# A change to a kernel

A Trainium2 kernel in raw Bass. Each change is traced through the code before it is run; then its result is given, and at the end why.

## The inputs

From the reference program:

~~~python
D_MODEL = 1024
BATCH = 1
SEQ = 1024
DEPTH = 2
DEC_BATCH = 8
DEC_SEQ = 8
PAST_LEN = 1024
PAGE_SIZE = 128
HEAD_DIM = 64
A_HEADS = 16
A_KV_HEADS = 4
A_GROUP = A_HEADS // A_KV_HEADS
A_WINDOW = 128
A_Q_W = A_HEADS * HEAD_DIM
A_KV_W = A_KV_HEADS * HEAD_DIM
A_QKV_WIDTH = A_Q_W + 2 * A_KV_W
B_SLOTS = 8
B_PATTERNS = ((128, 1), (512, 4), (2048, 16))
B_N_GROUPS = len(B_PATTERNS)
B_HEADS = B_N_GROUPS * B_SLOTS
B_MAX_WINDOW = max(w for w, _ in B_PATTERNS)
D_FF = -(-8 * D_MODEL // (3 * 256)) * 256
N_A_LAYERS = DEPTH // 2
N_B_LAYERS = DEPTH - N_A_LAYERS
BLOCK = 128
EPS = 1e-6
NEG = -1e30
kernel_name = 'yoco_swa_sink_dilated_decode_step'
_drawn_inputs = setup_inputs
def setup_inputs(seed: int = 0) -> dict:
    key = jax.random.key(seed)
    ks = jax.random.split(key, 18)
    wa = min(A_WINDOW, PAST_LEN)
    wb = min(B_MAX_WINDOW, PAST_LEN)
    def nrm(k, shape, scale=1.0):
        return scale * jax.random.normal(k, shape, jnp.float32)
    return {
        'x_prompt': nrm(ks[0], (BATCH, SEQ, D_MODEL)),
        'x_sample': nrm(ks[1], (DEC_BATCH, DEC_SEQ, D_MODEL)),
        'cache_a_k': nrm(ks[2], (N_A_LAYERS, DEC_BATCH, wa, A_KV_HEADS, HEAD_DIM)),
        'cache_a_v': nrm(ks[3], (N_A_LAYERS, DEC_BATCH, wa, A_KV_HEADS, HEAD_DIM)),
        'cache_b_k': nrm(ks[4], (DEC_BATCH, wb, B_SLOTS, HEAD_DIM)),
        'cache_b_v': nrm(ks[5], (DEC_BATCH, wb, B_SLOTS, HEAD_DIM)),
        'g_attn': 1.0 + nrm(ks[6], (DEPTH, D_MODEL), 0.05),
        'g_ffn': 1.0 + nrm(ks[7], (DEPTH, D_MODEL), 0.05),
        'w_qkv_a': nrm(ks[8], (N_A_LAYERS, D_MODEL, A_QKV_WIDTH), D_MODEL ** -0.5),
        'sinks_a': nrm(ks[9], (N_A_LAYERS, A_HEADS), 0.5),
        'w_o_a': nrm(ks[10], (N_A_LAYERS, A_Q_W, D_MODEL), A_Q_W ** -0.5),
        'g_kv': 1.0 + nrm(ks[11], (D_MODEL,), 0.05),
        'w_kv_s': nrm(ks[12], (D_MODEL, 2 * B_SLOTS * HEAD_DIM), D_MODEL ** -0.5),
        'w_q_b': nrm(ks[13], (N_B_LAYERS, D_MODEL, B_HEADS * HEAD_DIM), D_MODEL ** -0.5),
        'w_o_b': nrm(ks[14], (N_B_LAYERS, B_SLOTS * HEAD_DIM, D_MODEL), (B_SLOTS * HEAD_DIM) ** -0.5),
        'w_gate_up': nrm(ks[15], (DEPTH, D_MODEL, 2 * D_FF), D_MODEL ** -0.5),
        'w_down': nrm(ks[16], (DEPTH, D_FF, D_MODEL), D_FF ** -0.5),
        'g_final': 1.0 + nrm(ks[17], (D_MODEL,), 0.05),
    }
def setup_inputs(seed=0):
    import zlib
    import numpy as np
    out = dict(_drawn_inputs(seed))
    spreads = {}
    factors = {}
    for name, (base, spread) in spreads.items():
        noise = np.random.default_rng([zlib.crc32(name.encode()), seed]).standard_normal(out[name].shape)
        drawn = base * np.exp(spread * noise) if base else spread * noise
        out[name] = __import__('jax').numpy.asarray(drawn.astype(out[name].dtype))
    for name, factor in factors.items():
        out[name] = (out[name] * factor).astype(out[name].dtype)
    return out
~~~

## The kernel

This version passes the check below. Parts that the changes do not touch are left out, as marked.

~~~python
import numpy as np
import concourse.bass as bass
from concourse import mybir
from concourse.alu_op_type import AluOpType as ALU
F32 = mybir.dt.float32
F32R = mybir.dt.float32r
ACT = mybir.ActivationFunctionType
P = 128
DM = 1024
SEQ = 1024
NEWB, NEWT = 8, 8
NEW = NEWB * NEWT
TOK = SEQ + NEW
KT = DM // P
# ... lines 15 to 29 left out
HALF = TOK // 2
CHK = HALF // 2
# ... lines 32 to 59 left out
        at = self.order.index(name) + 1
# ... lines 61 to 133 left out
def program(nc, t):
    from contextlib import ExitStack
    ctx = ExitStack()
    with ctx:
        base = [16512]
        def at(name, shape, off, dt=F32):
            return nc.alloc_sbuf_tensor_at(name, shape, dt, offset=off)
# ... lines 141 to 145 left out
        XT = at("XT", [P, KT * TOK], take(KT * W4))
# ... lines 147 to 161 left out
        EPSB = at("EPSB", [P, 1], take(4))
        SM = at("SM", [P, 96], take(384))
        R = base[0]
        assert R + 80640 <= 229344, R
        H4 = 4 * HALF
        o_slots = (o_wh, o_wl, o_wh + 4096, o_wl + 4096)
        SLH = [at(f"SLH{q}", [P, HP * P], o_slots[q], F32R) for q in range(4)]
        SLL = [at(f"SLL{q}", [P, HP * P], o_slots[q] + 4 * HP * P, F32R) for q in range(4)]
        ROWS = [at(f"ROW{r}", [P, KT * P], o) for r, o in enumerate((o_raw, o_raw + 4096, R + 69632, R + 52224))]
        XS = at("XS", [P, HP * P], R + 73728)
        o_xt = 16512
        o_hid = [R + 60928] + [o_xt + 2 * W4 * s for s in (3, 0, 1, 2)]
        GS = [at(f"GS{q}", [P, TOK], o_hid[q]) for q in range(5)]
        US = [at(f"US{q}", [P, TOK], o_hid[q] + W4) for q in range(5)]
        def home_parts(h):
            kind, i = h
            if kind == "X":
                return o_xh + H4 * i, o_xl + H4 * i
            at0 = R + W4 * i if kind == "R" else R + 60928 + W4 * i
            return at0, at0 + H4
        HOMES = [("X", i) for i in range(16)] + [("R", i) for i in range(12)] + [("S", i) for i in range(2)]
        BH = {h: at(f"BH_{h[0]}{h[1]}", [P, HALF], home_parts(h)[0], F32R) for h in HOMES}
        BL = {h: at(f"BL_{h[0]}{h[1]}", [P, HALF], home_parts(h)[1], F32R) for h in HOMES}
        BF = {h: at(f"BF_{h[0]}{h[1]}", [P, HALF], home_parts(h)[1]) for h in HOMES}
        TH = {f"{name}{kk}": BH[h] for (name, kk), h in PIECE_HOME.items()}
        TL = {f"{name}{kk}": BL[h] for (name, kk), h in PIECE_HOME.items()}
        TF = {f"{name}{kk}": BF[h] for (name, kk), h in PIECE_HOME.items()}
        PLAINS = [dict(TF), dict(TF)]
        for kk in range(HP - 1):
# ... lines 191 to 196 stand in the diff
        SQS = at("SQS", [P, MT * P], R + 76032)
        SQ1 = at("SQ1", [P, 2, TOK], R + 52224)
        def square_home(norm, k, j):
            if norm in (2, 4):
                return SQ[:, k % 2, :] if k else SQS[:, 0:TOK]
            return (SQ1 if norm else SQ)[:, j, :]
        QA = at("QA", [P, 2, SEQ], R)
        KA = at("KA", [P, 2 * TOK], R + 8192)
        VA = at("VA", [P, MT, 256], R + 16896)
        TABA = at("TABA", [P, 16, 256], R + 26112)
        QNA = at("QNA", [P, 8, NEW], R + 42496)
        QNS = at("QNS", [P, 2, NEWB, 32], R + 44544)
        SA = at("SA", [P, 6, 2, 260], R + 46592)
        PA = [at("PA0", [P, 2, 512], R + 59072), at("PA1", [P, 2, 512], R)]
        SB = at("SB", [P, 3, 1024], o_wh)
        PT = at("PT", [P, 2, 512], o_wh + 12288)
        WHV = at("WHV", [P, 2, KT * P], R + 42496, F32R)
        WLV = at("WLV", [P, 2, KT * P], R + 50688, F32R)
        KCA = at("KCA", [P, NEWB, 2, P], R + 26112)
        VCA = at("VCA", [P, NEWB, 256], R + 63168)
        PSA = at("PSA", [P, NEWB, 192], R + 46592)
        PTA = at("PTA", [P, NEWB, P], R + 59072)
        PTN = at("PTN", [P, NEWB, P], R + 34304)
        TSA = at("TSA", [P, P + 120], R + 76032)
        QB = at("QB", [P, 12 * TOK], R)
        QBR = at("QBR", [P, 12 * TOK], R, F32R)
        KB = at("KB", [P, 4 * SEQ], R + 52224)
        KNB = at("KNB", [P, 4, NEW], R + 68608)
        VNB = at("VNB", [P, 512], R + 69632)
        VST = at("VST", [P, MT, 512], R)
        WH2 = at("WH2", [P, 2, KT * P], R + 18432, F32R)
        WL2 = at("WL2", [P, 2, KT * P], R + 26624, F32R)
        VG = [at("VG0", [P, 8, 512], o_xh), at("VG1", [P, 8, 512], o_xh + 16384)]
        KP = [at("KP4", [P, 4 * SEQ], o_xl), at("KP16", [P, 4 * SEQ], o_xl + 16384)]
        TAB = [at("TAB1", [P, 8, 256], o_raw), at("TAB4", [P, 8, 256], R + 71680), at("TAB16", [P, 8, P], o_raw)]
        ST = at("ST", [P, NG, 8, 16], o_xh + 32768)
        CM = at("CM", [P, 2, 8, 16], R + 71680)
        CW = at("CW", [P, NG, 8, 8], R + 72704)
        CS = at("CS", [P, NG, 8, 8], R + 73472)
        CB = at("CB", [P, 2, 512], o_xh + 28672)
        CT = [at("CT0", [P, 8, 8], R + 74240), at("CT1", [P, 8, 8], R + 74496)]
        TSB = at("TSB", [P, R16 + R4 + R1], R + 74752)
        KEY_HOMES, VALUE_HOMES = (R + 52224, o_xl), (o_xh + 16384, o_xh, o_wh + 4096)
        KC = [at(f"KC{b}", [P, 4, KEPT], KEY_HOMES[b % 2]) for b in range(NEWB)]
        VC = [at(f"VC{b}", [P, 6, 512], VALUE_HOMES[b % 3]) for b in range(NEWB)]
        SQN = [at("SQN0", [P, NG, 4, 32], o_xl + 32768), at("SQN1", [P, NG, 4, 32], o_xl + 12288)]
        TSW = at("TSW", [P, NG, 120], o_xl + 13824)
        OS = at("OS", [P, P], o_xl + 15264)
        PSB = at("PSB", [P, 2, SCOLS], o_xl + 16384)
        PTS = at("PTS", [P, 7, P], o_xl + 27136)
        PS = ctx.enter_context(nc.psum_tensor("PS", [P, 8, 512], F32))
        names = """raw0 raw1 wh wl slab free0 free1 vps vev_act vev_dve const gain pad
            sq sqs sums std rb xh xn xfree silu yg yt yout tsq tadd tcol tstd trst trow scaled
            part gev gu_u gr gm ht hs rev xsp hst0 hst1 bl0 bl1 bl2 bh bq row0 row1 row2 row3 ws gwh gwl th tl ta tf
            qev a_free a_score a_ttr a_exp a_rl a_norm a_tr a_pev0 a_pev1 a_pv a_out ohi olo
            score ttr exp tr pev0 pev1 pv oev stats cm0 cm1 c_d c_x c_op coef c_b c_t c_mul c_add c_hi c_lo
# ... lines 253 to 259 stand in the diff
        ds = bass.ds
        hid = [nc.dram_tensor(f"hid{l}", (PAIRS, E7, P, HALF), F32, kind="Internal").ap() for l in range(2)]
        xsp = [nc.dram_tensor(f"xsp{l}", (KT, P, TOK), F32, kind="Internal").ap() for l in range(2)]
        def bank_parts(j):
            return ((PS[:, 3 * j:3 * j + 2, 0:384], 0, 768), (PS[:, 3 * j + 2:3 * j + 3, 0:CH[2][1]], 768, CH[2][1]))
        def like(ap, j_cols):
            return ap.rearrange("p (c n) -> p c n", c=2 if j_cols == 768 else 1)
        def loop(eng, lo, hi, body):
            if hi - lo == 1:
                body(lo)
            elif hi > lo:
                with eng.Fori(lo, hi, 1) as i:
                    body(i)
        def groups_done(eng, name):
            for j in range(2):
                eng.wait_ge(S[f"free{j}"], PLAN.groups[name] + PLAN.count[name] // 2)
        def keys_of(b):
            w = t["bk_in"]
            w = w[b] if isinstance(b, int) else w[ds(b, 1)].rearrange("b f k -> (b f) k")
            return w.rearrange("(c p) k -> p c k", p=P)[:, :, 0:KEPT]
        def values_of(b):
            w = t["bv_in"]
            w = w[b] if isinstance(b, int) else w[ds(b, 1)].rearrange("b k d -> (b k) d")
            return w.rearrange("(c p) d -> p c d", p=P)[:, 0:6]
        def copies(sp, c):
            sp.dma_start(t["bkS"][c], t["bk_in"][c, :, NEWT:PAST]).then_inc(S["copies"], 16)
            sp.dma_start(t["bvS"][c], t["bv_in"][c, NEWT:PAST, :]).then_inc(S["copies"], 16)
            if c == 0:
                sp.dma_start(t["akS"], t["ak_in"][:, :, NEWT:P]).then_inc(S["copies"], 16)
                sp.dma_start(t["avS"], t["av_in"][:, NEWT:P, :]).then_inc(S["copies"], 16)
# ... lines 290 to 314 left out
        def store_q(n, j, r):
            at = q_at(n // 4, n % 4)
            q = QB[:, at * TOK:at * TOK + SEQ].rearrange("p (r i) -> p r i", r=r)
            for c, w in ((0, 384), (1, 384), (2, 256)):
                src = PS[:, 3 * j + c, 0:w].rearrange("p (i r) -> p r i", r=r)
                rb = RB[:, 384 * c:384 * c + w].rearrange("p (i r) -> p r i", r=r)
                nc.vector.tensor_tensor(q[:, :, 384 * c // r:(384 * c + w) // r], src, rb, ALU.mult)
            nc.vector.tensor_tensor(QB[:, at * TOK + SEQ:(at + 1) * TOK], PS[:, 3 * j + 2, 256:320], RB[:, SEQ:TOK], ALU.mult).then_inc(S[f"free{j}"], 1)
# ... lines 323 to 338 left out
        def v_phase(eng, s, which, dst, is_act):
            for m in range(0 if is_act else 1, MT, 2):
# ... lines 341 to 346 left out
                else:
                    nc.vector.tensor_scalar(dst(m), PS[:, v_bank(which, m), 0:256], RST[:, m:m + 1], None, ALU.mult).then_inc(S["vev_dve"], 1)
# ... lines 349 to 363 left out
        def half(ap, h):
            return ap[:, h * HALF:(h + 1) * HALF]
        def pieced(ap):
            return ap.rearrange("p (c n) -> p c n", c=2)
        ACC = (0, 6, 2, 4)
        ROW_BANKS = (6, 7, 0)
        def acc(a):
            return PS[:, ACC[a]:ACC[a] + 2, 0:CHK]
        def x_half(k, h):
            return XT[:, k * TOK + h * HALF:k * TOK + (h + 1) * HALF]
# ... lines 374 to 386 left out
        def _(sp):
# ... lines 388 to 403 left out
            for k in range(2):
                sp.dma_start(XT[:, k * TOK:(k + 1) * TOK], t["xT"][k]).then_inc(xin[k], 16)
            for j in range(2):
                sp.dma_start(RAW[:, j, part_k:], t["w_kA"][j][:, part_k:]).then_inc(S[f"raw{j}"], 16)
            for k in range(2, KT):
                sp.dma_start(XT[:, k * TOK:(k + 1) * TOK], t["xT"][k]).then_inc(xin[k], 16)
# ... lines 410 to 423 left out
            for k in range(KT):
                sp.wait_ge(S["ohi"], k + 1)
                sp.wait_ge(S["olo"], k + 1)
                sp.dma_start(XT[:, k * TOK:(k + 1) * TOK], t["xT"][k]).then_inc(xin[k], 16)
# ... lines 428 to 451 left out
            def spill(l, m):
                sp.wait_ge(S[f"free{m % 2}"], PLAN.groups[("oA", "oB")[l]] + m // 2 + 1)
                sp.dma_start(xsp[l][m], XT[:, m * TOK:(m + 1) * TOK]).then_inc(S["xsp"], 16)
# ... lines 455 to 457 left out
            def back(l, mm, kp):
                sp.wait_ge(S["xsp"], 16 * KT * (l + 1))
                all_stored(l, kp)
                for m in (2 * mm, 2 * mm + 1):
                    sp.dma_start(XT[:, m * TOK:(m + 1) * TOK], xsp[l][m]).then_inc(xin[m], 16)
            def store(l, f):
# ... lines 464 to 466 left out
                if f % 2 == 0:
# ... lines 468 to 470 left out
                    sp.dma_start(hid[l][kp, 0], half(U, 0)).then_inc(S[q], 16)
                    sp.wait_ge(S["hs"], 4 * (PAIRS * l + kp) + 1)
                    sp.dma_start(hid[l][kp, 4], half(G, 0)).then_inc(S[q], 16)
                    return
                sp.wait_ge(S["ht"], 2 * F + 2)
                for e, h in ((1, 0), (5, 1)):
                    sp.dma_start(hid[l][kp, e], half(U, h)).then_inc(S[q], 16)
                sp.wait_ge(S["hs"], 4 * (PAIRS * l + kp) + 3)
                for e, h in ((3, 0), (2, 1)):
                    sp.dma_start(hid[l][kp, e], half(G, h)).then_inc(S[q], 16)
                sp.wait_ge(S["hs"], 4 * (PAIRS * l + kp) + 4)
                sp.dma_start(hid[l][kp, 6], half(GS[hidden_slot(f - 1)], 1)).then_inc(S[q], 16)
# ... lines 483 to 495 left out
            def ffn_in(l):
# ... lines 497 to 501 left out
                for n in range(2, FT):
                    rows(l, n)
                    store(l, n - 2)
                    if n in (5, 9, 13, 17):
                        copies(sp, 4 * l + n // 4 - 1)
# ... lines 507 to 568 left out
            sp.wait_ge(S["rows_out"], 80)
            keys_in(0)
            sp.wait_ge(S["exp"], 64)
            u1 = t["u"][1].rearrange("(h p b) d -> h p b d", h=2, b=4)
            for h in range(2):
                sp.dma_start(u1[h][:, :, 0:16], ST[:, 1].rearrange("p (b h) d -> p h b d", h=2)[:, h]).then_inc(S["stats"], 16)
            sp.wait_ge(S["score"], C2)
            sp.wait_ge(S["pv"], C2)
            values_in(0)
            keys_in(1)
            sp.wait_ge(S["ttr"], 64)
            sp.dma_start(TSB[:], t["tabSB"]).then_inc(S["tsb"], 16)
            sp.dma_start(TSW[:], t["tabSW"]).then_inc(S["tsb"], 16)
            sp.wait_ge(S["stats"], 32)
            sp.dma_start(CM[:, 0], t["u"][1].rearrange("(b p) d -> p b d", p=P)[:, :, 0:16]).then_inc(S["cm0"], 16)
            sp.wait_ge(S["exp"], 96)
            u2 = t["u"][2].rearrange("(i k r) d -> r i k d", k=8, r=2)
            for r in range(2):
                sp.dma_start(u2[r][:, :, 0:16], ST[64 * r:64 * r + 64, 2]).then_inc(S["stats"], 16)
            sp.wait_ge(S["stats"], 64)
            sp.dma_start(CM[:, 1], t["u"][2].rearrange("(b p) d -> p b d", p=P)[:, :, 0:16]).then_inc(S["cm1"], 16)
            sp.wait_ge(S["tr"], 2 * C3)
            sp.wait_ge(S["pv"], C3)
            values_in(1)
            for b in range(2, NEWB):
                sp.wait_ge(S["sb_s"], b - 1)
                keys_in(b)
                if b > 2:
                    sp.wait_ge(S["sb_pv"], b - 2)
                values_in(b)
            slabs("oB", t["w_oB"])
# ... lines 600 to 606 stand in the diff
            sp.wait_ge(S["copies"], 16 * 18)
            sp.wait_ge(S["rows_out"], 16 * 5)
        @block.gpsimd
        def _(pool):
            nc.gpsimd.memset(EPSB[:], EPS).then_inc(S["pad"], 1)
            nc.gpsimd.memset(SQS[:, TOK:], 0.0).then_inc(S["pad"], 1)
            nc.gpsimd.memset(ONES[:], 1.0).then_inc(S["pad"], 1)
            pool.wait_ge(S["gain"], 16)
            def scale(name, gain, lo=0, hi=None):
                s0, n = PLAN.first[name], PLAN.count[name]
                def pair(i):
                    for j in range(2):
                        s = s0 + 2 * i + j
                        pool.wait_ge(S[f"raw{j}"], 16 * raw_count(s, j))
                        w = RAW[:, j, :].rearrange("p (k n) -> p k n", k=KT)
                        g = GAIN[:, gain * KT:(gain + 1) * KT].unsqueeze(2).to_broadcast([P, KT, P])
                        nc.gpsimd.tensor_tensor(w, w, g, ALU.mult).then_inc(S["scaled"], 1)
                loop(pool, lo, n // 2 if hi is None else hi, pair)
            def scale_keys(j, lo):
                w = RAW[:, j, lo * P:(lo + 4) * P].rearrange("p (k n) -> p k n", k=4)
                g = GAIN[:, lo:lo + 4].unsqueeze(2).to_broadcast([P, 4, P])
                nc.gpsimd.tensor_tensor(w, w, g, ALU.mult).then_inc(S["scaled"], 1)
            for j in range(2):
                pool.wait_ge(S[f"ka{j}"], 16)
                scale_keys(j, 0)
            for j in range(2):
                pool.wait_ge(S[f"raw{j}"], 16)
                scale_keys(j, 4)
            scale("vA", 0)
            scale("qA", 0, 0, 1)
            def scale_one(name, x, gain):
# ... lines 638 to 640 left out
                g = GAIN[:, gain * KT:(gain + 1) * KT].unsqueeze(2).to_broadcast([P, KT, P])
                nc.gpsimd.tensor_tensor(w, w, g, ALU.mult).then_inc(S["scaled"], 1)
            groups_done(pool, "kA")
            ka = KA[:].rearrange("p (a n) -> p a n", a=2)
            pool.dma_start(t["akT"], ka[:, :, SEQ - P:TOK]).then_inc(S["rows_out"], 16)
            pool.wait_ge(S["vev_act"], 5)
            pool.wait_ge(S["vev_dve"], 4)
            pool.dma_start(t["avN"][0:P], VA[:, 7, :]).then_inc(S["rows_out"], 16)
            pool.dma_start(t["avN"][P:P + NEW], VA[0:NEW, 8, :]).then_inc(S["rows_out"], 16)
            for x in (2, 3):
                scale_one("qA", x, 0)
            def weigh(U):
# ... lines 653 to 655 left out
                nc.gpsimd.tensor_tensor(p, p, SM[:, 24 + 2 * b:26 + 2 * b].unsqueeze(2).to_broadcast([P, 2, w]),
                                        ALU.mult).then_inc(S["a_norm"], 1)
# ... lines 658 to 666 left out
            pool.dma_start(t["bkT"], KB[:]).then_inc(S["rows_out"], 16)
            pool.dma_start(t["bkN"], KNB[:]).then_inc(S["rows_out"], 16)
# ... lines 669 to 702 left out
                x = PSB[:, b % 2, :]
                pool.wait_ge(S["sb_exp"], b + 1)
                nc.gpsimd.tensor_tensor(x[:, 256:512], x[:, 256:512], x[:, R16:R16 + 256], ALU.add).then_inc(S["sb_add"], 1)
                new = R16 + R4 + R1
                nc.gpsimd.tensor_tensor(x[:, new:new + NEW], x[:, new:new + NEW], x[:, new + NEW:new + 2 * NEW], ALU.add).then_inc(S["sb_add"], 1)
                pool.wait_ge(S["sb_add"], 5 * b + 1)
                nc.gpsimd.tensor_tensor(x[:, 448:512], x[:, 448:512], x[:, R16 + R4:R16 + R4 + 64], ALU.add).then_inc(S["sb_add"], 1)
                nc.gpsimd.tensor_tensor(x[:, 960:1024], x[:, 960:1024], x[:, R16 + R4 + 64:R16 + R4 + R1], ALU.add).then_inc(S["sb_add"], 1)
                pool.wait_ge(S["sb_add"], 5 * b + 2)
                nc.gpsimd.tensor_tensor(x[:, new:new + NEW], x[:, new:new + NEW], x[:, new + 2 * NEW:new + 3 * NEW], ALU.add).then_inc(S["sb_add"], 1)
            sample(0)
            pool.wait_ge(S["sb_stage"], 2)
            pool.wait_ge(S["score"], C2)
            nc.gpsimd.memset(SQN[1][:], 0.0).then_inc(S["sb_zero"], 1)
            pool.wait_ge(S["sb_zero"], 2)
            sample(1)
            pool.wait_ge(S["sb_stage"], 4)
            sample(2)
            pool.wait_ge(S["sb_stage"], 6)
            pattern_sums(0)
            pattern_sums(1)
            pool.wait_ge(S["sb_add"], 10)
            for b in range(NEWB):
                if b + 3 < NEWB:
                    sample(b + 3)
                pool.wait_ge(S["sb_stage"], 2 * min(b + 4, NEWB))
                for n in pieces(b):
                    add(n // 2, n % 2)
                    pool.wait_ge(S["c_add"], 2 * n + 2)
# ... lines 732 to 737 stand in the diff
                s, nk = PLAN.first[name] + x, PLAN.depth[name]
                if after is not None and not (isinstance(s, int) and s < 2):
                    act.wait_ge(S["slab"], s + 1 - after)
                if name[0] == "o":
                    act.wait_ge(S[f"raw{j}"], 16 * raw_count(s, j))
                else:
                    act.wait_ge(S["scaled"], 2 + PLAN.scaled[name] + x + 1)
                nc.scalar.copy(to[:, j, 0:nk * P], RAW[:, j, 0:nk * P]).then_inc(S["wh"], 1)
            def t_phase(name, evac, prefetch=True, turn=None):
                s0, n = PLAN.first[name], PLAN.count[name]
                def pair(i, last=False):
                    for j in range(2):
                        if not last:
                            split_hi(name, 2 * i + j + 2, j)
                        elif turn is not None:
                            split_hi(PLAN.next(name), j, j, turn, 4)
                        elif prefetch and PLAN.next(name) and not (j and name == "oA"):
                            split_hi(PLAN.next(name), j, j)
                        if evac:
                            evac(i, j, s0 + 2 * i + j)
                loop(act, 0, n // 2 - 1, pair)
                pair(n // 2 - 1, True)
            def start(name):
                for j in range(2):
                    split_hi(name, j, j)
            def squares(norm, k, j):
                q = KT * norm + k
                if k >= 2 + (norm in (2, 4)):
                    act.wait_ge(S["sqs"], q - 1)
                nc.scalar.activation(square_home(norm, k, j), XT[:, ds(k * TOK, TOK)], ACT.Square).then_inc(S["sq"], 1)
            def high(k):
                nc.scalar.copy(XH[:, ds(k * TOK, TOK)], XT[:, ds(k * TOK, TOK)]).then_inc(S["xh"], 1)
# ... lines 770 to 777 left out
            def key_weights(j, lo):
                h = slice(lo * P, (lo + 4) * P)
                if lo == 0:
                    act.wait_ge(S["scaled"], j + 1)
                    nc.scalar.copy(WH[:, j, h], RAW[:, j, h]).then_inc(S["kwh"], 1)
                else:
                    act.wait_ge(S["scaled"], 2 + j + 1)
                    nc.scalar.copy(WH[:, j, h], RAW[:, j, h]).then_inc(S["wh"], 1)
# ... lines 786 to 818 left out
            def probs_a(p):
# ... lines 820 to 822 left out
                nc.scalar.copy(PA[set_a(p)][:, 1, :], PS[:, bank_a(2 * p + 1), :]).then_inc(S["a_pev1"], 1)
            def out_a(n):
                act.wait_ge(S["a_pv"], 2 * n + 2)
                at = (n // 2) * TOK + 512 * (n % 2)
                nc.scalar.copy(XT[:, at:at + 512], PS[:, 6 + n % 2, :]).then_inc(S["a_out"], 1)
            def out_hi(k):
# ... lines 829 to 833 left out
                nc.scalar.copy(XH[:, k * TOK:k * TOK + SEQ], XT[:, k * TOK:k * TOK + SEQ]).then_inc(S["ohi"], 1)
# ... lines 835 to 855 left out
            for q in range(2):
                act.wait_ge(S["sa_tr"], q + 1)
                nc.scalar.copy(PTA[:, 4 * q:4 * q + 4, :], PS[:, (2, 5)[q], :].rearrange("p (b n) -> p b n", b=4)).then_inc(S["sa_evA"], 1)
            for a in range(2):
                act.wait_ge(S["sa_pv"], a + 1)
                for kk in range(2):
                    src = PS[64 * kk:64 * kk + 64, (2, 5)[a], :].rearrange("p (b k g i) -> p k g b i", b=8, k=2, g=4)[:, kk]
                    dst = XH[64 * kk:64 * kk + 64, 0:KT * TOK].rearrange("p (k n) -> p k n", k=KT)[:, 4 * a:4 * a + 4, SEQ:TOK]
                    nc.scalar.copy(dst.rearrange("p g (b i) -> p g b i", b=8), src).then_inc(S["sa_out"], 1)
            def by_gain(k, a=0, w=TOK):
                x = XT[:, k * TOK + a:k * TOK + a + w]
                nc.scalar.activation(x, x, ACT.Copy, scale=GAIN[:, 5 * KT + k:5 * KT + k + 1]).then_inc(S["yg"], 1)
# ... lines 868 to 874 left out
            def sum_hi(l, name, kk):
# ... lines 876 to 878 left out
                nc.scalar.copy(TH[f"{name}{kk}"][:], PLAINS[l][f"{name}{kk}"][:]).then_inc(S["th"], 1)
            def prepare(l, y):
# ... lines 881 to 906 left out
                nc.scalar.copy(tiles_of(SLH[slot_of(y)], w), src).then_inc(S["gwh"], 1)
            def operand_hi(l, i):
                h = OPERANDS[i][3]
                act.wait_ge(*operand_ready(l, i))
                nc.scalar.copy(BH[h][:], BF[h][:]).then_inc(S["bh"], 1)
# ... lines 912 to 914 left out
            def operands_first(m):
                if m == 1:
                    act.wait_ge(S["rows_out"], 48)
# ... lines 918 to 985 left out
            def first_copy(l, f):
# ... lines 987 to 993 left out
                nc.scalar.copy(pieced(half(US[hidden_slot(f)], 0)), acc(0)).then_inc(S["gu_u"], 1)
            def silu(l, f, h):
                act.wait_ge(S["gr"], 2 * (FT * l + f) + h + 1)
                g = half(GS[hidden_slot(f)], h)
# ... lines 998 to 1003 left out
            def factor_rows(l):
                for c, (a, w) in enumerate(CH):
                    act.wait_ge(S["trow"], 3 * l + c + 1)
                    nc.scalar.copy(RBF[:, a:a + w], PS[:, ROW_BANKS[c], 0:w]).then_inc(S["rb"], 1)
# ... lines 1008 to 1053 left out
            def down(l, n):
# ... lines 1055 to 1066 left out
                nc.scalar.copy(pieced(UB[0][:]), acc(0)).then_inc(S["gu_u"], 1)
# ... lines 1068 to 1114 left out
            t_phase("kB", None, turn=WH2)
# ... lines 1116 to 1133 left out
            def probs_b(c):
# ... lines 1135 to 1137 left out
                nc.scalar.copy(PT[:, 1, :], PS[:, 3, :]).then_inc(S["pev1"], 1)
# ... lines 1139 to 1153 left out
            def sample_keys(b):
# ... lines 1155 to 1157 left out
                nc.scalar.copy(PTS[:, 0:4, :], PS[:, 5, :].rearrange("p (c n) -> p c n", c=4)).then_inc(S["sb_evA"], 1)
                act.wait_ge(S["sb_tr"], 2 * b + 2)
                nc.scalar.copy(PTS[:, 4:6, :], PS[:, 6, 0:256].rearrange("p (c n) -> p c n", c=2)).then_inc(S["sb_evA"], 1)
                nc.scalar.copy(PTS[0:64, 6, :], PS[0:64, 6, 256:384]).then_inc(S["sb_evA"], 1)
# ... lines 1162 to 1167 left out
            def sample_out(b):
                act.wait_ge(S["sb_otr"], b + 1)
                for kk in range(2):
                    src = PS[64 * kk:64 * kk + 64, 7, P:2 * P].rearrange("p (a n) -> p a n", a=4)[:, :, 8 * kk:8 * kk + 8]
                    dst = outputs(QBR, 1)[64 * kk:64 * kk + 64, :, SEQ + b * NEWT:SEQ + (b + 1) * NEWT]
                    nc.scalar.copy(dst, src).then_inc(S["sb_oh"], 1)
            def merge_spread(p, h, g):
# ... lines 1175 to 1178 left out
                c = CW[:, g, 4 * h:4 * h + 4, 2 * p:2 * p + 2].unsqueeze(3).to_broadcast([P, 4, 2, HD])
                nc.scalar.copy(CB[:, n % 2, :].rearrange("p (b k d) -> p b k d", b=4, k=2), c).then_inc(S["c_b"], 1)
            def merge_hi(p):
                act.wait_ge(S["c_add"], 4 * p + 4)
                nc.scalar.copy(outputs(QBR, 1)[:, p, 0:SEQ], outputs(QB, 0)[:, p, 0:SEQ]).then_inc(S["c_hi"], 1)
# ... lines 1184 to 1191 left out
            for b in range(NEWB):
# ... lines 1193 to 1206 left out
                    merge_hi(b // 2)
                if b == NEWB - 2:
                    act.wait_ge(S["sb_pv"], NEWB - 2)
                    act.wait_ge(S["rows_out"], 80)
                    start("oB")
            output_tiles(1, "oB", 3)
            ffn(1)
            def last_square(m, h, step):
                tile_final(1, NB - 1, step)
                if m == 6 and h == 0:
                    act.wait_ge(S["sqs"], 5 * KT - 3)
                if m == 7 and h == 1:
                    act.wait_ge(S["sqs"], 5 * KT - 2)
                nc.scalar.activation(half(SQ[:, m % 2, :], h), x_half(m, h), ACT.Square).then_inc(S["tsq"], 1)
            def last_root(h):
                act.wait_ge(S["tcol"], 4 - h)
                std = STD[:, 6 * h:6 * h + 6].rearrange("p (c m) -> p c m", c=2)
                col = PS[:, 7 - h, 0:6].rearrange("p (c m) -> p c m", c=2)
                nc.scalar.activation(std[:, :, 0:2], col[:, :, 0:2], ACT.Sqrt, bias=EPSB[:], scale=1.0 / DM)
                nc.scalar.activation(std[0:16, :, 2:3], col[0:16, :, 2:3], ACT.Sqrt, bias=EPSB[0:16],
                                     scale=1.0 / DM).then_inc(S["tstd"], 1)
            last_square(6, 0, 2)
            last_square(7, 1, 8)
            last_square(6, 1, 9)
            act.wait_ge(S["tsq"], 3)
            by_gain(6)
            by_gain(7, HALF, HALF)
            last_square(7, 0, 10)
            last_root(1)
# ... lines 1236 to 1241 stand in the diff
                dve.wait_ge(S["wh"], s + 1)
                nc.vector.tensor_tensor(lo[:, j, 0:nk * P], RAW[:, j, 0:nk * P], hi[:, j, 0:nk * P].bitcast(F32),
                                        ALU.subtract).then_inc(S["wl"], 1)
            def t_phase(name, evac, prefetch=True, peel=False, turn=None):
                s0, n, nk = PLAN.first[name], PLAN.count[name], PLAN.depth[name]
                def pair(i, last=False):
                    for j in range(2):
                        s = s0 + 2 * i + j
                        if not last:
                            split_lo(s + 2, j, nk)
                        elif turn is not None:
                            split_lo(s + 2, j, nk, *turn)
                        elif prefetch and PLAN.next_depth(name) and not (j and name == "oA"):
                            split_lo(s + 2, j, PLAN.next_depth(name))
                        if evac:
                            evac(i, j, s)
                if peel:
                    pair(0)
                loop(dve, int(peel), n // 2 - 1, pair)
                pair(n // 2 - 1, True)
            def start(name):
                for j in range(2):
                    split_lo(PLAN.first[name] + j, j, PLAN.depth[name])
            def low(x, k, j=None):
                dve.wait_ge(S["xh"], KT * NORMED[x] + k + 1)
                nc.vector.tensor_tensor(XL[:, ds(k * TOK, TOK)], XT[:, ds(k * TOK, TOK)],
                                        XH[:, ds(k * TOK, TOK)].bitcast(F32), ALU.subtract).then_inc(S["xn"], 1)
            def add_squares(norm, k, j):
                dve.wait_ge(S["sq"], KT * norm + k + 1)
# ... lines 1271 to 1287 left out
            def key_weights(j, lo):
                h = slice(lo * P, (lo + 4) * P)
                dve.wait_ge(S["kwh" if lo == 0 else "wh"], j + 1)
                nc.vector.tensor_tensor(WL[:, j, h], RAW[:, j, h], WH[:, j, h].bitcast(F32),
                                        ALU.subtract).then_inc(S["kwl" if lo == 0 else "wl"], 1)
# ... lines 1293 to 1306 left out
            def times_rms(dst, j, off, w):
                c = off // 384
                ps = PS[:, 3 * j:3 * j + 2, 0:384] if w == 768 else PS[:, 3 * j + c:3 * j + c + 1, off - 384 * c:off - 384 * c + w]
                return nc.vector.tensor_tensor(like(dst, w), ps, like(RB[:, off:off + w], w), ALU.mult)
# ... lines 1311 to 1333 left out
            def scores_a(U):
# ... lines 1335 to 1338 left out
                nc.vector.tensor_copy(SA[:, b, :, 256:257], NSINK[:, 2 * u:2 * u + 2].unsqueeze(2))
                dve.sem_inc(S["turn"], 1)
# ... lines 1341 to 1358 left out
            def out_lo(k):
                dve.wait_ge(S["ohi"], k + 1)
                nc.vector.tensor_tensor(XL[:, k * TOK:k * TOK + SEQ], XT[:, k * TOK:k * TOK + SEQ],
# ... lines 1362 to 1367 left out
            nc.vector.tensor_scalar(NSINK[:], SINK[:], -1.0, None, ALU.mult).then_inc(S["nsink"], 1)
# ... lines 1369 to 1389 left out
            nc.vector.tensor_scalar(SINKS[:, 1:2], SINKS[:, 0:1], -1.0, None, ALU.mult).then_inc(S["nsink"], 1)
# ... lines 1391 to 1408 left out
            nc.vector.tensor_tensor(PSA[:], PSA[:], SM[:, 48:56].unsqueeze(2).to_broadcast([P, NEWB, 192]),
                                    ALU.mult).then_inc(S["sa_p"], 1)
# ... lines 1411 to 1420 left out
            def add_tile(n, j):
                for ps, off, w in bank_parts(j):
                    x = like(XT[:, ds(n * TOK + off, w)], w)
                    ins = nc.vector.tensor_tensor(x, x, ps, ALU.add)
                return ins
            def block_lo(l, name, kk):
                k, h = {"B11": (2 * kk, 0), "B21": (2 * kk + 1, 0), "B22": (2 * kk + 1, 1)}[name]
                dve.wait_ge(S["th"], piece_count(PIECES_HI, l, f"{name}{kk}"))
                nc.vector.scalar_tensor_tensor(TL[f"{name}{kk}"][:], x_half(k, h), gain_of(l, k), TH[f"{name}{kk}"][:].bitcast(F32),
                                               ALU.mult, ALU.subtract).then_inc(S["tl"], 1)
            def sum_of(l, name, kk):
# ... lines 1432 to 1436 left out
                nc.vector.scalar_tensor_tensor(PLAINS[l][f"{name}{kk}"][:], x_half(k, h), gain_of(l, k), PLAINS[l][f"{other}{kk}"][:],
                                               ALU.mult, ALU.subtract).then_inc(S["tf"], 1)
# ... lines 1439 to 1471 left out
            def operands_first(m):
                if m == 1:
                    dve.wait_ge(S["rows_out"], 48)
# ... lines 1475 to 1542 left out
            def gate_early(l, f):
# ... lines 1544 to 1546 left out
                nc.vector.tensor_tensor(pieced(half(g, 0)), pieced(half(u, 0)), acc(2), ALU.add).then_inc(S["gev"], 1)
            def gate_scaled(l, f, h):
                F, g = FT * l + f, GS[hidden_slot(f)]
                dve.wait_ge(S["gev"], 7 * F + (1, 6)[h])
                nc.vector.tensor_tensor(half(g, h), half(g, h), half(RBF, h), ALU.mult).then_inc(S["gr"], 1)
            def with_p6(l, f):
                F, g, u = FT * l + f, GS[hidden_slot(f)], US[hidden_slot(f)]
                dve.wait_ge(*item_done(l, E7 * f + 2))
                nc.vector.tensor_tensor(pieced(half(g, 1)), pieced(half(u, 0)), acc(1), ALU.add).then_inc(S["gev"], 1)
            def with_p7(l, f):
# ... lines 1557 to 1559 left out
                nc.vector.tensor_tensor(pieced(half(u, 0)), pieced(half(g, 1)), acc(3), ALU.add).then_inc(S["gev"], 1)
            def with_p5(l, f):
# ... lines 1562 to 1564 left out
                nc.vector.tensor_tensor(pieced(half(g, 1)), pieced(half(g, 1)), acc(0), ALU.add).then_inc(S["gev"], 1)
                nc.vector.tensor_tensor(pieced(half(u, 1)), pieced(half(u, 0)), acc(0), ALU.add).then_inc(S["gev"], 1)
            def gate_late(l, f):
# ... lines 1568 to 1570 left out
                nc.vector.tensor_tensor(pieced(half(g, 1)), pieced(half(g, 1)), acc(2), ALU.add).then_inc(S["gev"], 1)
            def by_rms(l, f, h):
                F, g = FT * l + f, GS[hidden_slot(f)]
                dve.wait_ge(S["silu"], 2 * F + h + 1)
                nc.vector.tensor_tensor(half(g, h), half(g, h), half(RBF, h), ALU.mult).then_inc(S["gm"], 1)
            def up_late(l, f):
# ... lines 1577 to 1579 left out
                nc.vector.tensor_tensor(pieced(half(u, 0)), pieced(half(u, 0)), acc(3), ALU.add).then_inc(S["gev"], 1)
            def hidden(l, f, h):
# ... lines 1582 to 1584 left out
                nc.vector.tensor_tensor(half(u, h), half(u, h), half(g, h), ALU.mult).then_inc(S["ht"], 1)
# ... lines 1586 to 1588 left out
            def hidden_sums(l, f):
                K, g, u = 4 * (PAIRS * l + f // 2), GS[hidden_slot(f)], US[hidden_slot(f)]
                dve.wait_ge(S["ht"], 2 * (FT * l + f) + 2)
                if f % 2 == 0:
                    nc.vector.tensor_tensor(half(g, 0), half(u, 1), half(u, 0), ALU.subtract).then_inc(S["hs"], 1)
# ... lines 1594 to 1596 left out
                nc.vector.tensor_tensor(half(g, 0), half(u, 1), half(u0, 1), ALU.subtract).then_inc(S["hs"], 1)
                nc.vector.tensor_tensor(half(g, 1), half(u, 1), half(g0, 0), ALU.subtract).then_inc(S["hs"], 1)
                dve.wait_ge(S["hs"], K + 3)
                nc.vector.tensor_tensor(half(g0, 1), half(u, 0), half(g, 1), ALU.subtract).then_inc(S["hs"], 1)
# ... lines 1601 to 1662 left out
            def down(l, n):
# ... lines 1664 to 1667 left out
                both = XT[:, t1 * TOK:(t1 + 1) * TOK].rearrange("p (h n) -> p h n", h=2)
# ... lines 1669 to 1691 left out
                step(2, pieced(x11), pieced(x11), acc(2))
# ... lines 1693 to 1700 left out
                step(3, pieced(UB[0][:]), pieced(UB[0][:]), acc(1))
# ... lines 1702 to 1709 left out
                step(5, pieced(UB[1][:]), pieced(UB[0][:]), acc(3))
                step(6, both, both, UB[1][:].unsqueeze(1).to_broadcast([P, 2, HALF]))
# ... lines 1712 to 1720 left out
                step(7, pieced(x12), pieced(x12), acc(0))
                step(8, pieced(x22), pieced(x22), acc(0))
# ... lines 1723 to 1734 left out
                step(9, pieced(x12), pieced(x12), acc(2))
# ... lines 1736 to 1738 left out
            def last_part(l, n):
# ... lines 1740 to 1742 left out
                x21 = pieced(x_half(t1, 0))
                nc.vector.tensor_tensor(x21, x21, acc(3), ALU.add).then_inc(S["rev"], 1)
            def add_half(m, h, n):
# ... lines 1746 to 1749 left out
                total = half(SQS, h)
                nc.vector.tensor_tensor(total, total, half(SQ[:, m % 2, :], h), ALU.add).then_inc(S["tadd"], 1)
# ... lines 1752 to 1768 left out
            t_phase("kB", evac_rows(KB, KNB), turn=(WH2, WL2))
# ... lines 1770 to 1785 left out
            def scores_b(c):
# ... lines 1787 to 1789 left out
                for e, (U, w) in enumerate(CALLS[c]):
# ... lines 1791 to 1794 left out
                    dve.sem_inc(S["turn"], 1)
# ... lines 1796 to 1824 left out
            def coefficients():
                mins = lambda x: x[:, :, :, 0:8]
                sums = lambda x: x[:, :, :, 8:16]
                over = lambda x, n: x[:].unsqueeze(1).to_broadcast([P, n, 8, 8])
# ... lines 1829 to 1840 left out
                nc.vector.tensor_tensor(CS[:, 0], CW[:, 0], ST[:, 0, :, 8:16], ALU.mult)
                for x in range(2):
                    ins = nc.vector.tensor_tensor(CS[:, 1 + x], CW[:, 1 + x], CM[:, x, :, 8:16], ALU.mult)
# ... lines 1844 to 1850 left out
                for g in range(NG):
                    ins = nc.vector.tensor_tensor(CW[:, g], CW[:, g], CT[1][:], ALU.mult)
                ins.then_inc(S["coef"], 1)
            def merge_product(p, h, g):
# ... lines 1855 to 1857 left out
                nc.vector.tensor_tensor(x, x, as_tokens(PS[:, 2 * (n % 2), :], g), ALU.mult).then_inc(S["c_mul"], 1)
# ... lines 1859 to 1863 left out
            def sample(b):
# ... lines 1865 to 1869 left out
                dve.sem_inc(S["turn"], 1)
                n = 0
                for bank, c0, w, tab, off in segs:
# ... lines 1873 to 1877 left out
                    dve.sem_inc(S["turn"], 1)
# ... lines 1879 to 1892 left out
                    hi, lo = (outputs(QBR, z)[64 * kk:64 * kk + 64, :, SEQ + b * NEWT:SEQ + (b + 1) * NEWT] for z in (1, 2))
                    nc.vector.tensor_tensor(lo, src, hi.bitcast(F32), ALU.subtract).then_inc(S["sb_ol"], 1)
            sample(0)
            coefficients()
            sample(1)
            for b in range(NEWB):
                if b + 1 == NEWB:
                    start("oB")
                sums(b)
                n = pieces(b)
                if n:
                    merge_product(n[0] // 2, n[0] % 2, 0)
                    merge_product(n[0] // 2, n[0] % 2, 1)
                if b + 2 < NEWB:
                    sample(b + 2)
                if n:
                    merge_product(n[0] // 2, n[0] % 2, 2)
                sample_out(b)
                for x in n[1:]:
                    for g in range(NG):
                        merge_product(x // 2, x % 2, g)
                if b % 2 == 1:
                    merge_lo(b // 2)
            dve.wait_ge(S["rows_out"], 80)
            output_tiles(1, "oB", 3)
            ffn(1)
            def last_reciprocal(h):
                dve.wait_ge(S["tstd"], 2 + 2 - h)
                rst, std = (x[:, 6 * h:6 * h + 6].rearrange("p (c m) -> p c m", c=2) for x in (RST, STD))
                nc.vector.reciprocal(rst[:, :, 0:2], std[:, :, 0:2])
                nc.vector.reciprocal(rst[0:16, :, 2:3], std[0:16, :, 2:3]).then_inc(S["trst"], 1)
            def last_product(h, k):
                dve.wait_ge(S["trow"], 6 + 2 - h)
                dve.wait_ge(S["yg"], k + 2 if k < KT - 2 else 8 if h else 9)
                y = XT[:, k * TOK:(k + 2) * TOK].rearrange("p (t h c n) -> p t h c n", t=2, h=2, c=2)[:, :, h]
                b = 2 * (1 - h)
                nc.vector.tensor_tensor(y, y, PS[:, b:b + 2, 0:CHK].unsqueeze(1).to_broadcast([P, 2, 2, CHK]), ALU.mult).then_inc(S["yt"], 1)
            last_reciprocal(1)
            add_half(7, 0, 4)
# ... lines 1932 to 1938 stand in the diff
            mm = nc.tensor.matmul
            def tiles(x, first=0):
                return lambda k, a, n: x[:, (k + first) * TOK + a:(k + first) * TOK + a + n]
            def slab(s, j, nk, hi, lo, fill, operand, release=False, wh=WH, wl=WL):
                pe.wait_ge(S["wl"], s + 1)
                if not (isinstance(fill, int) and fill == 0):
                    pe.wait_ge(S[f"free{j}"], fill)
                for k in range(nk):
                    if operand:
                        operand(k)
                    for n, (w, x) in enumerate(((wh, hi), (wh, lo), (wl, hi))):
                        for c, (a, width) in enumerate(CH):
                            ins = mm(PS[:, 3 * j + c, 0:width], w[:, j, k * P:(k + 1) * P], x(k, a, width),
                                     start=(k == 0 and n == 0), stop=(k == nk - 1 and n == 2))
                    if release and k < nk - 1:
                        ins.then_inc(S["xfree"], 1)
                ins.then_inc(S["slab"], 1)
            def t_phase(name, hi, lo, operand, norm=None, columns=False, last=False, release=False, skip=0):
                s0, n, nk, g0 = PLAN.first[name], PLAN.count[name], PLAN.depth[name], PLAN.groups[name]
                def pair(i, free=False):
                    for j in range(2):
                        if name == "kB" and isinstance(i, int) and i == 0:
                            pe.wait_ge(S["rev"], 10 * len(CK) * QP - 1 + j)
                        slab(s0 + 2 * i + j, j, nk, hi, lo, g0 + i, operand, free and j == 1)
                        if norm is not None and isinstance(i, int) and i + j == 0:
                            sums(norm, columns)
                if norm is not None:
                    pair(0)
                loop(pe, skip if norm is None else 1, n // 2 - last - release, pair)
# ... lines 1968 to 2021 left out
            for k in range(KT):
                pe.wait_ge(S["xh"], k + 1)
                for j in range(2):
                    if k == 0:
                        pe.wait_ge(S["kwh"], j + 1)
# ... lines 2027 to 2029 left out
                for j in range(2):
                    if k == 0:
                        pe.wait_ge(S["kwl"], j + 1)
# ... lines 2033 to 2214 left out
            def product(l, n, e, a):
                q, w = slot_of(E7 * n + e), wide(n)
                pe.wait_ge(S["gwl"], NI * l + E7 * n + e + 1)
                for k in range(w):
                    hi, lo = operand(l, n, e, k)
                    for i, (s, x) in enumerate(((SLH[q], hi), (SLH[q], lo), (SLL[q], hi))):
                        for c in range(2):
                            ins = mm(PS[:, ACC[a] + c, 0:CHK], s[:, k * P:(k + 1) * P], x[:, c * CHK:(c + 1) * CHK],
# ... lines 2223 to 2231 left out
            def factor_rows(l):
                pe.wait_ge(S["trst"], l + 1)
                pe.wait_ge(S["gev"], 7 * FT * l + 5)
                for m in range(MT):
                    n = min(P, TOK - m * P)
                    ins = nc.tensor.transpose(PS[:, ROW_BANKS[m // 3], m % 3 * P:m % 3 * P + n],
                                              RST[0:n, m:m + 1].to_broadcast([n, P]), IDN[0:n, 0:n])
                    if m % 3 == 2:
                        ins.then_inc(S["trow"], 1)
# ... lines 2241 to 2420 left out
            def last_columns(h):
                pe.wait_ge(S["tadd"], 4 - h)
                for c in range(2):
                    for m in range(3):
                        a = h * HALF + c * CHK + m * P
                        n = min(P, CHK - m * P)
                        ins = mm(PS[0:n, 7 - h, 3 * c + m:3 * c + m + 1], SQS[:, a:a + n], ONES[:, 0:1], start=True, stop=True)
                ins.then_inc(S["tcol"], 1)
            def last_rows(h):
                pe.wait_ge(S["trst"], 4 - h)
                for c in range(2):
                    for m in range(3):
                        n = min(P, CHK - m * P)
                        at = 6 * h + 3 * c + m
                        ins = nc.tensor.transpose(PS[:, 2 * (1 - h) + c, m * P:m * P + n], RST[0:n, at:at + 1].to_broadcast([n, P]),
                                                  IDN[0:n, 0:n])
                ins.then_inc(S["trow"], 1)
# ... lines 2438 to 2555 left out
~~~

## The check

Each version is built for the chip and then run in the instruction-level simulator with its race detector on. The run must end, and the outputs must be finite and agree with the reference within bounds. A version can fail by a data race, a semaphore race, a deadlock, NaN or inf, wrong values, a read of memory that it has not written, or a refusal by the build. The simulator fills memory that was never written with NaN and refuses most reads of bytes that still belong to an earlier tile. The race detector takes semaphore waits and drains, with what follows from them, as order. Queue order serves between TensorE's matmuls and transposes, except in the row-tile case below; on another engine it does not order a compute instruction's write after an earlier compute instruction's read, whatever the distance. It also counts as data races, when nothing orders them, two engines on one PSUM bank and 32-partition quadrant, reads included; two matmuls from different row tiles of one tiling mode into one bank and quadrant; and two Pool instructions in which different Q7 cores both read or both write the same 16 partitions, the cores being counted from each operand's start partition. A wait on an engine's compute instruction covers its earlier compute instructions. Most reads of SBUF or PSUM bytes last written under another tensor's name are refused, padding included.

## Change 1, to the kernel above

~~~diff
--- before.py
+++ after.py
@@ -191,6 +191,7 @@
             PLAINS[0][f"T1{kk}"] = at(f"T1F{kk}", [P, HALF], R + 60928 + H4 * (3, 1, 0)[kk])
             PLAINS[1][f"T3{kk}"] = PLAINS[0][f"T1{kk}"]
             PLAINS[0][f"T2{kk}"] = at(f"T2F{kk}", [P, HALF], home_parts(PIECE_HOME["T4", kk])[0])
+        LAST = at("LAST", [P, TOK], R)
         UB = [at(f"UB{i}", [P, HALF], R + 56576 + H4 * i) for i in range(2)]
         SQ = at("SQ", [P, 2, TOK], R + 60928)
         RB, RBF = at("RB", [P, TOK], R + 71680), at("RBF", [P, TOK], R + 56576)
@@ -253,7 +254,7 @@
             tabA nsink tab1 tab4 tab16 kperm vnew vst_out vg0 vg1
             cA tsa sa_q sa_s sa_ttr sa_exp sa_es sa_p sa_tr sa_evA sa_evD sa_pv sa_out sa_outlo
             kc0 kc1 vc0 vc1 vc2 tsb sb_stage sb_zero sb_s sb_ttr sb_exp sb_add sb_p sb_tr sb_evA sb_pv sb_os sb_otr sb_oh sb_ol
-            ka0 ka1 kwh kwl turn rows_out copies""".split()
+            ka0 ka1 kwh kwl turn rows_out copies lrow yp""".split()
         S = {n: ctx.enter_context(nc.semaphore("s_" + n)) for n in names}
         xin = [ctx.enter_context(nc.semaphore(f"s_xin{k}")) for k in range(KT)]
         block = ctx.enter_context(nc.Block())
@@ -600,7 +601,10 @@
             ffn_in(1)
             for h in (1, 0):
                 for k in range(0, KT, 2):
-                    sp.wait_ge(S["yt"], 4 * (1 - h) + k // 2 + 1)
+                    if k == KT - 2:
+                        sp.wait_ge(S["yp"], 2 - h)
+                    else:
+                        sp.wait_ge(S["yt"], 3 * (1 - h) + k // 2 + 1)
                     sp.dma_start(t["yT"][k:k + 2, :, h * HALF:(h + 1) * HALF].rearrange("k p n -> p k n"),
                                  XT[:].rearrange("p (k n) -> p k n", k=KT)[:, k:k + 2, h * HALF:(h + 1) * HALF]).then_inc(S["yout"], 16)
             sp.wait_ge(S["yout"], 16 * 8)
@@ -732,6 +736,11 @@
                 if b + 2 < NEWB:
                     pattern_sums(b + 2)
                     pool.wait_ge(S["sb_add"], 5 * b + 15)
+            for h in (1, 0):
+                pool.wait_ge(S["lrow"], 2 - h)
+                pool.wait_ge(S["yg"], 8 if h else 9)
+                y = XT[:, (KT - 2) * TOK:].rearrange("p (t h n) -> p t h n", t=2, h=2)[:, :, h]
+                nc.gpsimd.tensor_tensor(y, y, half(LAST, h).unsqueeze(1).to_broadcast([P, 2, HALF]), ALU.mult).then_inc(S["yp"], 1)
         @block.scalar
         def _(act):
             def split_hi(name, x, j, to=WH, after=2):
@@ -1236,6 +1245,9 @@
             act.wait_ge(S["tsq"], 4)
             by_gain(7, 0, HALF)
             last_root(0)
+            for h in (1, 0):
+                act.wait_ge(S["trow"], 6 + 2 - h)
+                nc.scalar.copy(pieced(half(LAST, h)), PS[:, 2 * (1 - h):2 * (1 - h) + 2, 0:CHK]).then_inc(S["lrow"], 1)
         @block.vector
         def _(dve):
             def split_lo(s, j, nk, hi=WH, lo=WL):
@@ -1932,7 +1944,7 @@
             last_product(1, 0)
             last_product(1, 2)
             last_reciprocal(0)
-            for h, k in ((1, 4), (1, 6), (0, 0), (0, 2), (0, 4), (0, 6)):
+            for h, k in ((1, 4), (0, 0), (0, 2), (0, 4)):
                 last_product(h, k)
         @block.tensor
         def _(pe):
~~~

### Trace

1. The hunks, in order.
   - SBUF names: `LAST = at("LAST", [P, TOK], R)`, 1088 fp32 per partition, 4352 bytes, at R..R+4352.
   - Semaphores: `lrow` and `yp` are added.
   - Sync queue: the four stores per half wait on `yt` (3 per half) for k = 0, 2, 4, and on `yp` for k = 6.
   - Pool: two new multiplies of XT tiles 6 and 7 by LAST, after `lrow` and `yg`, incrementing `yp`.
   - ScalarE: after `last_root(0)`, two copies from PSUM banks 0,1 (h=1) and 2,3 (h=0) into LAST, after `trow`, incrementing `lrow`.
   - VectorE: `last_product(1, 6)` and `last_product(0, 6)` are dropped.

2. Sizes. TOK = 1024+64 = 1088, HALF = 544, CHK = 272. `pieced(half(LAST, h))` is [P, 2, 272], and the source `PS[:, b:b+2, 0:CHK]` is [P, 2, 272]. Pool's `y` is XT[:, 6*1088:] seen as (t=2, h=2, n=544) with h picked, so [P, 2, 544]. The LAST operand broadcasts to [P, 2, 544]. All Pool operands are in SBUF, so the Trainium skill's PSUM page (GpSimd cannot touch PSUM) is respected. ScalarE reads PSUM and writes fp32 to SBUF, which is legal.

3. Store counts. `yt` is now raised by products (1,0), (1,2), (1,4), (0,0), (0,2), (0,4), six in all. Sync waits for h=1: 1, 2, 3, then `yp` 1. For h=0: 3+0+1 = 4, then 5, 6, then `yp` 2. Each wait names the right product. The `yout` total stays 8 stores, 128. No count is left unmet.

4. Is Pool's read of XT ordered after the gain? `by_gain(6)` and `by_gain(7, HALF, HALF)` make `yg` 7 and 8, and `by_gain(7, 0, HALF)` makes it 9. The six tiles before them give 6, consistent with the old `8 if h else 9`. Pool waits 8 for h=1 and 9 for h=0, and `lrow` is raised by ScalarE after all of these. Tile 7 low columns, still squared by `last_square(7, 0, 10)`, are also before `lrow` on ScalarE, and a wait on an engine's compute instruction covers its earlier compute instructions. This closes for both halves. VectorE now touches only tiles 0 to 5 here, and its earlier updates of tiles 6 and 7 precede the squares through ScalarE's waits as far as printed.

5. LAST against older tenants of R. Names at R include QB, QBR, VST and the BH home ("R", 0), whose uses sit in attention and in the FFN. The ScalarE copy comes after `last_root(0)`, which waits `tcol` 4; PE raises that in `last_columns(0)` after `tadd` 4, behind its earlier FFN matmuls. The lines giving the last writer of home R0 are left out, but both halves of LAST are written under that name before Pool reads them: `lrow` 1 covers half 1, and `lrow` 2 covers half 0. No suspicion of a stale-name read remains from the printed lines.

6. Do PE writes and the ScalarE reads meet safely? `last_rows(1)` writes banks 0 and 1 and raises `trow` to 7; `last_rows(0)` writes banks 2 and 3 and raises it to 8. The copy for h=1 waits 6+2-1 = 7, and for h=0 it waits 8. Each copy is after the transposes that fill its banks. While ScalarE reads banks 0 and 1, PE may write 2 and 3, which are different banks.
   The transpose rows cover 128+128+16 = 272 columns, equal to CHK, so no unwritten column is read.

7. Who else reads those banks? VectorE in `last_product(h, k)`: `dve.wait_ge(S["trow"], 6 + 2 - h)`, then `PS[:, b:b + 2, 0:CHK]` with b = 2*(1-h). For h=1 that is banks 0 and 1, all 128 partitions: the same banks, partitions and start condition (`trow` ≥ 7) as the ScalarE copy. The Trainium skill's PSUM page states that ScalarE and VectorE on one bank and quadrant at once is `PSUM_COLLISION`, reads against reads included, so this needs an ordering.

8. Is there an order by another path for h=1? VectorE runs `last_reciprocal(1)`, `add_half(7, 0, 4)`, `last_product(1, 0)`, `last_product(1, 2)`, `last_reciprocal(0)`, then (1,4). ScalarE's copy follows `last_root(0)`, which needs `tcol` 4, which needs `tadd` 4. That increment comes from `add_half(7, 0, 4)`, ahead of the products, so it says nothing of them.
   In the other direction, `last_product(1, 0)` and `(1, 2)` wait `trow` 7 and `yg` 2 and 4. These are raised before the ScalarE copy. `last_reciprocal(0)` waits `tstd` 4, raised by `last_root(0)`, also before the copy. So `last_product(1, 4)` is not ordered after the copy either. Nothing in VectorE's code waits on `lrow`, and nothing in ScalarE's tail waits on `yt`. Both directions are open for all three products.

9. For h=0: ScalarE's copy of banks 2 and 3 waits `trow` 8. `last_product(0, 0)`, `(0, 2)` and `(0, 4)` wait `trow` 8 and `yg` up to 6, on the same banks. No edge joins them. This is the same fault a second time. Timing makes it real as well: after `last_root(0)` ScalarE is idle and `trow` 7 is long met, so its h=1 copy starts while VectorE goes from `last_reciprocal(0)` to `last_product(1, 4)`, both released by `tstd`.

10. Deadlock? PE's `last_rows(0)` waits `trst` 4 from VectorE, which waits `tstd` 4 from ScalarE before its copies. There is no loop back through `lrow` or `yp`. Pool multiplies and VectorE products touch disjoint XT tiles (6,7 against 0..5). Semaphore increments on `lrow` come from ScalarE only and on `yp` from Pool only, so no semaphore is shared.

11. Weighing. Counts, shapes and the LAST buffer hold on the printed lines. The arithmetic is unchanged, so values would agree if reads did not collide. The fault is the unordered reads of banks 0,1 and 2,3 by ScalarE and VectorE, all quadrants, released by the same `trow` value. It does not hinge on a hidden line, since both tails are printed whole. The forecast is a PSUM bank conflict reported as a data race, first at banks 0 and 1.

Verdict before the run: it fails with a data race (chance of passing: 3 in 100).

### Result

The version failed with a data race.

~~~text
PsumBankConflict: PSUM bank conflict (core 0): Activation READ(PS) and the earlier DVE READ(PS) both use PSUM bank 0, partitions 0-31, and nothing orders them: the earlier instruction is DVE instruction #3196 and engine Activation is only synchronized with DVE instructions through #3194.
Prior Instruction I-11934 : DVE TensorTensor wait:S[s_yg]>=4 out=[dt.float32@XT_49_set+2720:[[8704, 128], [1088, 2], [1, 544]]] in=[dt.float32@XT_49_set+2720:[[8704, 128], [1088, 2], [1, 544]], dt.float32@PS_set:[[4096, 128], [0, 2], [512, 2], [1, 272]]] op=AluOpType.mult  update:S[s_yt]++1
Current Instruction I-5712 : ACT TensorCopy wait:S[s_trow]>=7 out=[dt.float32@LAST_184_set+544:[[1088, 128], [1, 544]]] in=[dt.float32@PS_set:[[4096, 128], [512, 2], [1, 272]]]  update:S[s_lrow]++1
~~~

## Trying a fix

Steps 7 to 9 found it: the ScalarE copy with `trow` 7 meets DVE #3196, `last_product(1, 2)` with `yg` 4, on bank 0, ordered only through #3194. The repair must order both halves: copy 1 after two products, every later product after its copy.

~~~diff
--- before.py
+++ after.py
@@ -1248,4 +1248,6 @@
             for h in (1, 0):
                 act.wait_ge(S["trow"], 6 + 2 - h)
+                if h:
+                    act.wait_ge(S["yt"], 2)
                 nc.scalar.copy(pieced(half(LAST, h)), PS[:, 2 * (1 - h):2 * (1 - h) + 2, 0:CHK]).then_inc(S["lrow"], 1)
         @block.vector
@@ -1946,4 +1948,5 @@
             last_reciprocal(0)
             for h, k in ((1, 4), (0, 0), (0, 2), (0, 4)):
+                dve.wait_ge(S["lrow"], 2 - h)
                 last_product(h, k)
         @block.tensor
~~~

Copy 1 follows products (1, 0) and (1, 2); (1, 4) follows `lrow` 1, and all products of half 0 follow `lrow` 2. No cycle arises: the first two products and `last_reciprocal(0)` need nothing from the copies, so `trow` 8 still comes. The increments keep their counts. The remaining risk is a left-out user of the bytes at R or of XT tiles 6 and 7, which the first message could have hidden; it looks small. Chance of passing: 90 in 100.

The patched version passed the check.

The run confirms that two `yt` products before copy 1 and `lrow` before the later products give the check its order; the patched version was not run on a chip. It cures the fault in both halves and keeps Pool's work. "copy 1 after two products" is one choice, not something a repair must do. No run tested either hunk alone.

## Why change 1 failed

The rule is in the check's text and in the Trainium skill's PSUM page: two engines on one bank and 32-partition quadrant collide, reads included, unless something orders them. A wait that both readers make on the transposes orders neither against the other. Before the change, only VectorE read these rows in the printed tail.

On a chip, overlapping reads raise `PSUM_COLLISION` and mostly return wrong data, so the fault harms there too (not run).

The trace in hindsight. The forecast was right, by the real cause. Steps 7 and 8 decided it. Step 9's timing remark, that the copy "starts while VectorE goes from `last_reciprocal(0)` to `last_product(1, 4)`", was a guess, and its words "both released by `tstd`" are false of the copy, which waits on `trow` and its own queue; the message names the earlier `last_product(1, 2)`, which step 8 had also left open. Step 9's second fault, banks 2 and 3 for h=0, was not reported in the first run; the patched version orders those reads too, by `lrow` 2. Step 5 rested on left-out lines for the last writer of R; the patched version keeps LAST there and passes the check.

To carry over. When a change gives a second engine a read of a PSUM bank, look for an order between the two readers themselves. A shared wait on the producer (`trow` here) orders neither reader against the other, and read against read on one bank and 32-partition quadrant counts as a collision.
